# A change to a kernel

A Trainium2 kernel in raw Bass. Each change is traced through the code before it is run; then its result is given, and at the end why.

## The inputs

From the reference program:

~~~python
D_MODEL = 1024
BATCH = 1
SEQ = 2048
DEPTH = 2
N_MIXERS = 3
HEAD_DIM = 64
N_HEADS = D_MODEL // HEAD_DIM
MIX_WIDTH = N_HEADS * HEAD_DIM
Q_BLOCK = 128
ROPE_THETA = 10000.0
NEG_INF = -1e30
PLE_DIM = 256
MAX_POS_OFFSET = 4096
DEEPNORM_ALPHA = (2 * DEPTH) ** 0.25
DEEPNORM_BETA = (8 * DEPTH) ** -0.25
LN_EPS = 1e-5
RMS_EPS = 1e-6
SWA_WINDOW = 128
SWA_KV_HEADS = 4
SWA_GROUP = N_HEADS // SWA_KV_HEADS
SWA_KV = SWA_KV_HEADS * HEAD_DIM
SWA_IN = MIX_WIDTH + 2 * SWA_KV + MIX_WIDTH
MLA_Q_LORA = 384
MLA_KV_LORA = 256
MLA_NOPE = 64
MLA_ROPE = 32
MLA_V = 64
MLA_IN = MLA_Q_LORA + MLA_KV_LORA + MLA_ROPE + MIX_WIDTH
NSA_KV_GROUPS = 4
NSA_GROUP = N_HEADS // NSA_KV_GROUPS
NSA_KV = NSA_KV_GROUPS * HEAD_DIM
CMP_BLOCK = 32
CMP_STRIDE = 16
SEL_BLOCK = 64
N_SEL = 8
SEL_Q_BLOCK = 32
SEL_FORCE = 1e9
NSA_WINDOW = 512
PHI_HIDDEN = 256
NSA_IN = MIX_WIDTH + 6 * NSA_KV + 3 * N_HEADS + MIX_WIDTH
kernel_name = 'hybrid_swa_mla_nsa_deepnorm'
def setup_inputs(seed: int = 0) -> dict:
    key = jax.random.key(seed)
    ks = list(jax.random.split(key, 40))
    def nrm(shape, scale):
        return jax.random.normal(ks.pop(), shape, jnp.float32) * scale
    def gain(shape):
        return 1.0 + nrm(shape, 0.02)
    x = nrm((BATCH, SEQ, D_MODEL), 1.0)
    p = nrm((DEPTH, BATCH, SEQ, PLE_DIM), 1.0)
    positions = (jax.random.randint(ks.pop(), (BATCH, 1), 0, MAX_POS_OFFSET, dtype=jnp.int32)
                 + jnp.arange(SEQ, dtype=jnp.int32)[None, :]).astype(jnp.int32)
    return {
        'x': x,
        'p': p,
        'positions': positions,
        'w_out': nrm((DEPTH, MIX_WIDTH, D_MODEL), MIX_WIDTH ** -0.5 * DEEPNORM_BETA),
        'ln_g': gain((DEPTH, D_MODEL)),
        'ln_b': nrm((DEPTH, D_MODEL), 0.02),
        'pe_gate': nrm((DEPTH, D_MODEL, D_MODEL), D_MODEL ** -0.5),
        'pe_proj': nrm((DEPTH, PLE_DIM, D_MODEL), PLE_DIM ** -0.5),
        'l0_w_in': nrm((D_MODEL, SWA_IN), D_MODEL ** -0.5),
        'l0_sinks': nrm((N_HEADS,), 0.5),
        'l1_w_in': nrm((D_MODEL, MLA_IN), D_MODEL ** -0.5),
        'l1_q_norm': gain((MLA_Q_LORA,)),
        'l1_kv_norm': gain((MLA_KV_LORA,)),
        'l1_w_uq': nrm((MLA_Q_LORA, N_HEADS * (MLA_NOPE + MLA_ROPE)), MLA_Q_LORA ** -0.5),
        'l1_w_ukv': nrm((MLA_KV_LORA, N_HEADS * (MLA_NOPE + MLA_V)), MLA_KV_LORA ** -0.5),
        'l2_w_in': nrm((D_MODEL, NSA_IN), D_MODEL ** -0.5),
        'l2_cmp_pos': nrm((CMP_BLOCK, HEAD_DIM), 0.1),
        'l2_phi_k1': nrm((CMP_BLOCK * HEAD_DIM, PHI_HIDDEN), (CMP_BLOCK * HEAD_DIM) ** -0.5),
        'l2_phi_k2': nrm((PHI_HIDDEN, HEAD_DIM), PHI_HIDDEN ** -0.5),
        'l2_phi_v1': nrm((CMP_BLOCK * HEAD_DIM, PHI_HIDDEN), (CMP_BLOCK * HEAD_DIM) ** -0.5),
        'l2_phi_v2': nrm((PHI_HIDDEN, HEAD_DIM), PHI_HIDDEN ** -0.5),
        'l3_w_in': nrm((D_MODEL, SWA_IN), D_MODEL ** -0.5),
        'l3_sinks': nrm((N_HEADS,), 0.5),
    }
def setup_inputs(seed=0):
    import zlib
    import numpy as np
    out = dict(_drawn_inputs(seed))
    spreads = {}
    factors = {'l0_sinks': 8.0, 'l1_q_norm': 8.0, 'l1_kv_norm': 8.0, 'l1_w_uq': 3.231}
    for name, (base, spread) in spreads.items():
        noise = np.random.default_rng([zlib.crc32(name.encode()), seed]).standard_normal(out[name].shape)
        drawn = base * np.exp(spread * noise) if base else spread * noise
        out[name] = __import__('jax').numpy.asarray(drawn.astype(out[name].dtype))
    for name, factor in factors.items():
        out[name] = (out[name] * factor).astype(out[name].dtype)
    return out
~~~

## The kernel

This version passes the check below. Parts that the changes do not touch are left out, as marked.

~~~python
import numpy as np
import concourse.bass as bass
from concourse import mybir
from concourse.alu_op_type import AluOpType as ALU
ACT = mybir.ActivationFunctionType
AX = mybir.AxisListType
F32 = mybir.dt.float32
F32R = mybir.dt.float32r
BF16 = mybir.dt.bfloat16
I32 = mybir.dt.int32
P = 128
D_MODEL = 1024
SEQ = 2048
DEPTH = 2
HEADS = 16
HEAD_DIM = 64
KV_HEADS = 4
GROUP = HEADS // KV_HEADS
# ... lines 19 to 23 left out
ALPHA = (2 * DEPTH) ** 0.25
LN_EPS = 1e-5
RMS_EPS = 1e-6
THETA = 10000.0
TC = 512
NTC = SEQ // TC
NB = SEQ // P
KD = D_MODEL // P
# ... lines 32 to 35 left out
def wait(eng, sem, value):
    if isinstance(value, int) and value <= 0:
        return
    eng.wait_ge(sem, value)
# ... lines 40 to 49 left out
def bcast(row, n):
    return row.partition_broadcast(n)
def tile_of(parts, i, tok):
    return (parts[:, i, tok] if isinstance(i, int) else parts[:, bass.ds(i, 1), tok].rearrange(
        "p o t -> p (o t)")).bitcast(F32)
class Scope:
    def __init__(self, nc, ctx, name):
        self.nc, self.ctx, self.name, self.sems = nc, ctx, name, []
        ctx.callback(self.close)
    def close(self):
        for sem in self.sems:
            self.nc.gpsimd.sem_clear(sem)
            self.nc.release_semaphore(sem)
    def sb(self, name, shape, dt=F32):
        return self.ctx.enter_context(self.nc.sbuf_tensor(f"{self.name}_{name}", shape, dt))
    def ps(self, name, shape, dt=F32):
        return self.ctx.enter_context(self.nc.psum_tensor(f"{self.name}_{name}", shape, dt))
    def sem(self, name):
        sem = self.nc.alloc_semaphore(f"{self.name}_{name}")
        if not name.split("_")[-1].startswith("stored"):
            self.sems.append(sem)
        return sem
def fill_constants(pool, consts, filled):
    n = 0
    for name, value in (("ident", 0.0), ("ident_b", 0.0), ("ones", 1.0), ("causal_t", 0.0), ("prev_t", 0.0),
# ... lines 75 to 81 stand in the diff
    for name in ("ident", "ident_b"):
        select(consts[name][:], ALU.not_equal, 1.0, 1, [[-1, P]])
    select(consts["causal_t"][:], ALU.is_ge, BIG, -1, [[0, GROUP], [1, P]])
    select(consts["prev_t"][:], ALU.is_gt, BIG, 1, [[0, GROUP], [-1, P]])
    select(consts["causal_q"][:], ALU.is_ge, BIG, 1, [[-1, P]])
    select(consts["window_q"][:, 0:P], ALU.is_gt, BIG, -1, [[1, P]])
    select(consts["window_q"][:, P:2 * P], ALU.is_ge, BIG, 1, [[-1, P]])
def gemm_phase(nc, consts, name, xs, w, segments, tables=None, v=None, prep=None, stats=None, key_rope=None,
               constants=False):
    from contextlib import ExitStack
    with ExitStack() as ctx:
        s = Scope(nc, ctx, name)
        pairs = sum(n for _, n, _ in segments)
        kinds = {kind for kind, _, _ in segments}
        kcs = [xs[0][1], xs[-1][1]]
        small = kcs[0] < KD
        hi, lo, pieces = [], [], []
# ... lines 99 to 107 left out
        hi, lo = [hi[0], hi[-1]], [lo[0], lo[-1]]
# ... lines 109 to 137 left out
        banks = [[s.ps(f"bank{b}{t}", [P, TC]) for t in range(NTC)] for b in range(2)]
        x_in = [s.sem(f"x_in{b}") for b in range(nx)]
        x_hi, x_lo = s.sem("x_hi"), s.sem("x_lo")
        w_in = [s.sem(f"w_in{b}") for b in range(2)]
        w_hi_ok = [s.sem(f"w_hi_ok{b}") for b in range(2)]
        w_lo_ok = [s.sem(f"w_lo_ok{b}") for b in range(2)]
        product = s.sem("product")
        bank_free = [s.sem(f"bank_free{b}") for b in range(2)]
        sets = 2 if small else 1
        making = tables is not None and "positions" in tables
        if tables:
            cos, sin = s.sb("cos", [P, SEQ]), s.sb("sin", [P, SEQ])
            temps = [[s.sb(f"t{n}{r}", [P, TC]) for n in "abcd"] for r in range(sets if "rope" in kinds else 1)]
# ... lines 151 to 168 stand in the diff
            prod, part = rings[0][1][0][:, 0, :], rings[0][1][0][:, 1, :]
        if "split" in kinds:
            out_h = [s.sb(f"out_h{b}", [P, SEQ], F32R) for b in range(2)]
            out_l = [s.sb(f"out_l{b}", [P, SEQ], F32R) for b in range(2)]
        if stats:
            square = s.sb("square", [P, TC])
            n_rows = len({row for g in stats["rows"].values() for row, _ in g if row is not None})
            sums = [s.sb(f"sums{r}", [P, SEQ]) for r in range(n_rows)]
            squared, added, sums_zero, row_sum, row_out, row_stored = (
                s.sem(n) for n in ("squared", "added", "sums_zero", "row_sum", "row_out", "row_stored"))
            row_items = [(r, t) for t in range(NTC) for r in range(n_rows)]
        if prep:
# ... lines 181 to 183 left out
            work = [s.sb(f"work{n}", [P, cols]) for n in range(1 if prep["kind"] == "divide" else 3)]
            fold_in, fold_steps, fold_root, fold_done, fold_stored = (
                s.sem(n) for n in ("fold_in", "fold_steps", "fold_root", "fold_done", "fold_stored"))
            if prep["kind"] == "divide":
                nf = 3
                factor = [s.sb(f"factor{b}", [P, 2, TC]) for b in range(nf)]
                factor_in = [s.sem(f"factor_in{b}") for b in range(nf)]
            else:
                n_fac = 2 if prep["kind"] == "layer" else 1
                chunk_fac = [[sig[:, 2 * b + n, :] for n in range(n_fac)] for b in range(2)] if "gate" in kinds else [
                    [s.sb(f"fac{b}{n}", [P, TC]) for n in range(n_fac)] for b in range(2)]
                factor_in = [s.sem(f"factor_in{b}") for b in range(2)]
                gain = s.sb("gain", [P, kcs[0]])
                bias = s.sb("bias", [P, kcs[0]]) if prep["kind"] == "layer" else None
                gain_in, x_centred = s.sem("gain_in"), s.sem("x_centred")
            x_scaled = s.sem("x_scaled")
# ... lines 200 to 208 stand in the diff
            kc_v = kcs[0]
            v_parts = -(-v_cols // TC)
            v_n = v_cols // v_parts
# ... lines 212 to 220 left out
            v_in, v_w_hi, v_w_lo, v_prod, v_hi, v_ready = (
                s.sem(n) for n in ("v_in", "v_w_hi", "v_w_lo", "v_prod", "v_hi", "v_ready"))
            v_stored = [s.sem(f"v_stored{b}") for b in range(2)]
            v_items = [(h, b) for h in range(v_parts) for b in range(NB)]
        if key_rope:
# ... lines 226 to 231 left out
            kr_in, kr_steps, kr_stored = (s.sem(n) for n in ("kr_in", "kr_steps", "kr_stored"))
        if constants:
            filled = s.sem("filled")
        block = ctx.enter_context(nc.Block())
        starts = [sum(n for _, n, _ in segments[:g]) for g in range(len(segments))]
        def stores_of(g):
            kind, n, _ = segments[g]
            sems = seg_sems[g]
            if kind == "rope":
# ... lines 241 to 247 stand in the diff
            return segments[g][0] if segments[g][0] in ("rope", "split") else "whole"
        def each_pair(eng, body, first_tables):
            for g, (kind, n, _) in enumerate(segments):
                end = g == len(segments) - 1
                def one(li, g=g, n=n, end=end):
                    follows = not (end and isinstance(li, int) and li == n - 1)
                    if isinstance(li, int) and li == 0 and eng is not nc.sync:
                        before = [h for h in range(g) if staging(h) == staging(g) or (making and g == tables_at)]
                        for sem, value in stores_of(before[-1]) if before else ():
                            eng.wait_ge(sem, value)
# ... lines 258 to 269 left out
        def _(sp):
# ... lines 271 to 324 left out
            if tables and not making:
                for tile, src in ((cos, tables["src"][0]), (sin, tables["src"][1])):
                    sp.dma_start(tile[:], src).then_inc(tab_in, 16)
# ... lines 328 to 337 stand in the diff
                    for tile, dst in ((cos, tables["dst"][0]), (sin, tables["dst"][1])):
                        sp.dma_start(dst, tile[:]).then_inc(tab_stored, 16)
            def body(g, li, i, follows):
                kind, _, arg = segments[g]
# ... lines 342 to 351 left out
                for b in range(2):
                    for t in range(NTC):
                        n = li * 8 + b * 4 + t
                        m = li * 4 + t
                        tok = slice(t * TC, (t + 1) * TC)
                        if kind == "resid":
                            wait(sp, sems["ready"], n)
                            sp.dma_start(old[:], arg["old"].rearrange("(r p) t -> r p t", p=P)[i * 2 + b, :, tok]
                                         ).then_inc(sems["old"], 16)
# ... lines 361 to 371 stand in the diff
                                sp.dma_start(arg["dst"][q][li * 2 + b], tile[:].bitcast(F32)
                                             ).then_inc(sems[f"stored{b}"], 16)
                        elif kind == "rope" and b == 1:
                            sp.wait_ge(sems["ready"], m + 1)
                            for h in range(2):
                                for q in range(2):
                                    sp.dma_start(arg["dst"][q][h, li, :, tok],
                                                 rope_out[t % sets][2 * h + q][:].bitcast(F32)
                                                 ).then_inc(sems[f"stored{t % sets}"], 16)
# ... lines 381 to 410 left out
        def _(act):
# ... lines 412 to 422 left out
            for n, (x, t, k, width) in enumerate(pieces):
                raw, high = ready_of(n), at_piece(hi, pieces[n])
# ... lines 425 to 444 left out
            def table_sines():
                for t in range(NTC if making else 0):
                    tok = slice(t * TC, (t + 1) * TC)
                    act.wait_ge(tab_args, t + 1)
                    act.activation(sin[:, tok], td[:], ACT.Sin)
                    act.activation(cos[:, tok], ta[:], ACT.Sin).then_inc(tab_done, 1)
            def body(g, li, i, follows):
                kind, _, arg = segments[g]
                sems = seg_sems[g]
                for b in range(2):
                    for t in range(NTC):
                        n = li * 8 + b * 4 + t
                        m = li * 4 + t
# ... lines 458 to 475 stand in the diff
                        elif kind == "split":
                            if t == 0:
                                wait(act, sems[f"stored{b}"], li * 32)
                            act.copy(out_h[b][:, t * TC:(t + 1) * TC], banks[b][t][:]).then_inc(sems["hi"], 1)
                        elif kind == "gate" and b == 0:
                            wait(act, sems["prod"], 0 if isinstance(li, int) and li == 0 else m - 3)
                            act.activation(sig[:, t, :], banks[0][t][:], ACT.Sigmoid).then_inc(sems["sig"], 1)
                        elif kind == "rope" and b == 1:
                            wait(act, sems[f"stored{t % sets}"], (li * (NTC // sets) + t // sets) * 64)
                            act.wait_ge(sems["sum_a"], m + 1)
                            act.copy(rope_out[t % sets][0][:], temps[t % sets][0][:]).then_inc(sems["hi_a"], 1)
                            act.wait_ge(sems["sum_b"], m + 1)
                            act.copy(rope_out[t % sets][2][:], temps[t % sets][2][:]).then_inc(sems["hi_b"], 1)
# ... lines 489 to 507 left out
        def _(dve):
# ... lines 509 to 513 left out
            def fold_factors():
                count = 0
                def step(op):
                    nonlocal count
                    op.then_inc(fold_steps, 1)
                    count += 1
                    dve.wait_ge(fold_steps, count)
# ... lines 521 to 541 left out
            def scale(n, x, t, k, width):
                if not prep or x != 0 or prep["kind"] == "divide":
                    return
                if prep["kind"] == "layer":
                    dve.wait_ge(x_centred, own[n] + 1)
                    raw = ready_of(n)
                else:
# ... lines 549 to 551 left out
                    raw = raw_of(n)
# ... lines 553 to 556 left out
            def lower(n, x, t, k, width):
                dve.wait_ge(x_hi, n + 1)
                low, high = at_piece(lo, pieces[n]), at_piece(hi, pieces[n]).bitcast(F32)
                raw = ready_of(n)
# ... lines 561 to 586 left out
            def table_angles():
# ... lines 588 to 592 left out
                def step(op):
                    nonlocal count
                    op.then_inc(tab_steps, 1)
                    count += 1
                    dve.wait_ge(tab_steps, count)
# ... lines 598 to 604 stand in the diff
                    step(vec.tensor_scalar(tb[:], tb[:], magic, None, ALU.subtract))
                    step(vec.scalar_tensor_tensor(tc_[:], tb[:], -c1, ang, ALU.mult, ALU.add))
                    step(vec.scalar_tensor_tensor(tc_[:], tb[:], -c2, tc_[:], ALU.mult, ALU.add))
                    step(vec.scalar_tensor_tensor(tc_[:], tb[:], -c3, tc_[:], ALU.mult, ALU.add))
                    if t:
                        dve.wait_ge(tab_done, t)
                    step(vec.tensor_scalar(td[:], tc_[:], 3.1415925, -3.1415925, ALU.min, ALU.max))
                    step(vec.scalar_tensor_tensor(tb[:], td[:], -1.0, td[:], ALU.mult, ALU.max))
                    assert count == TAB_STEPS * (t + 1)
                    vec.tensor_scalar(ta[:], tb[:], -1.0, float(np.pi / 2), ALU.mult, ALU.add).then_inc(tab_args, 1)
                dve.wait_ge(tab_done, NTC)
            def rotate(sems, i, m, t):
                a, c = banks[0][t], banks[1][t]
                tok = slice(t * TC, (t + 1) * TC)
                dve.wait_ge(product, product_of(i, 1, t) + 1)
                wait(dve, sems["ready"], m - (sets - 1))
# ... lines 621 to 625 left out
            def lower_parts(sems, m, t):
# ... lines 627 to 630 left out
                vec.tensor_tensor(out[3][:], second[:], out[2][:].bitcast(F32), ALU.subtract
                                  ).then_inc(sems["ready"], 1)
            def body(g, li, i, follows):
                kind, _, arg = segments[g]
                sems = seg_sems[g]
                for b in range(2):
                    for t in range(NTC):
                        n = li * 8 + b * 4 + t
                        m = li * 4 + t
# ... lines 640 to 647 stand in the diff
                        elif kind == "split":
                            dve.wait_ge(sems["hi"], n + 1)
                            vec.tensor_tensor(out_l[b][:, tok], banks[b][t][:], out_h[b][:, tok].bitcast(F32),
                                              ALU.subtract).then_inc(sems["ready"], 1)
                            dve.wait_ge(sems["ready"], n + 1)
                            dve.sem_inc(bank_free[b], 1)
# ... lines 654 to 662 stand in the diff
                        elif kind == "gate" and b == 1:
                            dve.wait_ge(sems["sig"], m + 1)
                            dve.wait_ge(product, product_of(i, 1, t) + 1)
                            wait(dve, sems["part"], m)
                            vec.tensor_tensor(prod[:], banks[1][t][:], sig[:, t, :], ALU.mult
                                              ).then_inc(sems["prod"], 1)
                            dve.wait_ge(sems["prod"], m + 1)
                            dve.sem_inc(bank_free[0], 1)
                            dve.sem_inc(bank_free[1], 1)
                            wait(dve, sems["ready"], m)
                            vec.tensor_tensor(part[:], prod[:], tile_of(lo[0], i, tok), ALU.add
                                              ).then_inc(sems["part"], 1)
# ... lines 675 to 697 left out
        def _(pe):
            def body(i):
# ... lines 700 to 702 left out
                for b, t in order:
# ... lines 704 to 706 left out
                    tok = slice(t * TC, (t + 1) * TC)
# ... lines 708 to 719 left out
            if v:
                pe.wait_ge(v_w_lo, 2 if shared else 1)
                for n, (h, blk) in enumerate(v_items):
# ... lines 723 to 727 left out
                    tok = slice(blk * P, (blk + 1) * P)
# ... lines 729 to 744 left out
                    nc.tensor.matmul(banks[0][n % 4][0:1, :], consts["ones"][:, 0:1],
                                     sums[r][:, t * TC:(t + 1) * TC], start=True, stop=True).then_inc(row_sum, 1)
        @block.gpsimd
        def _(pool):
# ... lines 749 to 755 left out
            if prep and prep["kind"] in ("divide", "layer"):
                for n, (x, t, k, width) in enumerate(pieces):
                    if x != 0:
                        continue
                    raw, scaled = raw_of(n), ready_of(n)
# ... lines 761 to 771 left out
            if key_rope:
                count = 0
                def step(op):
                    nonlocal count
                    op.then_inc(kr_steps, 1)
                    count += 1
                    pool.wait_ge(kr_steps, count)
# ... lines 779 to 785 left out
            def body(g, li, i, follows):
                kind, _, arg = segments[g]
                sems = seg_sems[g]
                for b in range(2):
                    for t in range(NTC):
                        n = li * 8 + b * 4 + t
                        m = li * 4 + t
                        tok = slice(t * TC, (t + 1) * TC)
                        if kind == "resid":
# ... lines 795 to 801 stand in the diff
                                               ).then_inc(added, 1)
                        elif kind == "raw":
                            row = stats["rows"][g][li * 2 + b][0]
                            pool.wait_ge(squared, n + 1)
                            if row is None:
                                pool.sem_inc(added, 1)
                            else:
                                pool.tensor_tensor(sums[row][:, tok], sums[row][:, tok], square[:], ALU.add
                                                   ).then_inc(added, 1)
# ... lines 811 to 818 stand in the diff
                            pool.wait_ge(sems["steps"], m * 4 + 2)
                            pool.tensor_tensor(x1_cos[:], x1_cos[:], x2_sin[:], ALU.subtract
                                               ).then_inc(sems["sum_a"], 1)
                            pool.wait_ge(sems["steps"], m * 4 + 4)
                            pool.tensor_tensor(x2_cos[:], x2_cos[:], x1_sin[:], ALU.add).then_inc(sems["sum_b"], 1)
            if stats and "raw" in kinds:
                for li in range(segments[0][1]):
# ... lines 826 to 830 left out
def attention_phase(nc, consts, name, cfg):
    from contextlib import ExitStack
    with ExitStack() as ctx:
# ... lines 834 to 844 left out
        k_lo = [s.sb(f"kl{b}", [kr, kw], F32R) for b in range(2)]
        vals = [s.sb(f"v{b}", [P, vb, P], F32R) for b in range(2)]
        prob = [s.sb(f"p{b}", [P, TC]) for b in range(3)]
# ... lines 848 to 853 stand in the diff
        m_t = s.sb("m_t", [blocks, P], F32R)
        o_low = s.sb("o_low", [HEAD_DIM, TC])
        o_sum = [s.sb(f"o_sum{b}", [HEAD_DIM, TC]) for b in range(2)]
        den_row = [s.sb(f"den_row{b}", [1, TC]) for b in range(2)]
        gate = [s.sb(f"gate{b}", [HEAD_DIM, TC]) for b in range(2)]
        o_out = [s.sb(f"o_out{b}", [HEAD_DIM, TC]) for b in range(2)]
        if sinks is not None:
            sink_q, sink_t = s.sb("sink_q", [P, GROUP]), s.sb("sink_t", [blocks, 1])
            sink_e = s.sb("sink_e", [blocks, P])
            sink_in, sink_e_ok, sink_e_stored = s.sem("sink_in"), s.sem("sink_e_ok"), s.sem("sink_e_stored")
# ... lines 864 to 867 left out
        den_ps = s.ps("den", [P, TC])
        ld_a, ld_b, mrow = ([s.sem(f"{n}{b}") for b in range(2)] for n in ("load_a", "load_b", "max_row"))
        gate_in, stored, den_stored = ([s.sem(f"{n}{b}") for b in range(2)]
                                       for n in ("gate_in", "stored", "den_stored"))
        (const_ok, scores, probs, p_hi_ok, p_lo_ok, summed, weighed, mx_prod, mx_done, m_done, m_turned,
# ... lines 873 to 878 stand in the diff
        ns = [len(x) for x in steps]
        ni = [len(x) for x in items]
        def step0(it, b):
            return it * sum(ns) + (ns[0] if b else 0)
        def chunk0(it, b):
            return it * 2 * chunks + b * chunks
# ... lines 885 to 897 left out
        def sums(it, b, k):
            return it * (upto[0][-1] + upto[1][-1]) + (upto[0][-1] if b else 0) + upto[b][k + 1]
        def sums_using(it, b, k):
            return sums(it, b, k + 1 if steps[b][k]["first"] and not alone(steps[b][k]) else k)
        last_step = [[max(k for k, st in enumerate(steps[b]) if st["chunk"] == c) for c in range(chunks)]
# ... lines 903 to 912 left out
        def is_first(it, b):
            return isinstance(it, int) and it == 0 and b == 0
# ... lines 915 to 1016 left out
        def _(pe):
            def mm(out, lhs, rhs, start, stop):
                return nc.tensor.matmul(out, lhs, rhs, start=start, stop=stop)
# ... lines 1020 to 1039 left out
            def turn(it, b):
                pe.wait_ge(m_done, unit(it, b) + 1)
                nc.tensor.transpose(mx_ps[0][0:blocks, 0:P], m_all[:], consts["ident"][:]).then_inc(m_turned, 1)
            def weigh(it, b, k):
# ... lines 1044 to 1047 left out
                if st["first"] and not (is_first(it, b) and c < 2):
                    pe.wait_ge(sum_ok, chunk0(it, b) + c - 1)
                if k == 0:
                    pe.wait_ge(ld_b[b], 16 * cfg["n_load_b"] * (it + 1))
                v = vals[b][:, st["v"], :]
                out = o_ps[c % 2][:, off:TC]
                mm(out, v, p_hi[buf(b, k)][:, off:TC], st["first"], False)
# ... lines 1055 to 1065 stand in the diff
                for e in late_chunk(it, b, k, lag + 1):
                    denominator(*e)
            for n in range(ni[0]):
# ... lines 1069 to 1107 left out
        def _(act):
            def sink_exp(it, b):
# ... lines 1110 to 1114 left out
                if not is_first(it, b):
# ... lines 1116 to 1118 left out
            def low_half(it, b, c):
                n = chunk0(it, b) + c
                act.wait_ge(weighed, step0(it, b) + last_step[b][c] + 1)
# ... lines 1122 to 1127 stand in the diff
                    act.wait_ge(den_stored[c % 2], 16 * (it * chunks + (chunks // 2 if b else 0) + c // 2))
# ... lines 1129 to 1134 stand in the diff
            sink_exp(0, 0)
            def body(it):
                for b in range(2):
                    follows = b == 0 or not (isinstance(it, int) and it == its - 1)
                    for k, st in enumerate(steps[b]):
# ... lines 1140 to 1143 left out
                        if e:
                            act.wait_ge(p_lo_ok, count(e))
                            act.wait_ge(summed, sums_using(*e))
# ... lines 1147 to 1159 left out
        def _(dve):
# ... lines 1161 to 1191 left out
            def negate(it, b):
                u = unit(it, b)
                dve.wait_ge(m_turned, u + 1)
                if not is_first(it, b):
                    dve.wait_ge(mrow[1 - b], 16 * (it + 1 if b else it))
# ... lines 1197 to 1202 stand in the diff
                if not (is_first(it, b) and c < 2):
                    dve.wait_ge(gated, n - 1)
                vec.tensor_tensor(o_sum[c % 2][:], o_ps[c % 2][0:HEAD_DIM, :], o_low[:], ALU.add
# ... lines 1206 to 1211 stand in the diff
            gather(0, 0)
            negate(0, 0)
            def body(it):
# ... lines 1215 to 1238 left out
        def _(pool):
# ... lines 1240 to 1244 left out
            def out_gate(it, b, c):
# ... lines 1246 to 1248 left out
                if not (is_first(it, b) and c < 2):
                    pool.wait_ge(stored[c % 2], 16 * (it * chunks + (chunks // 2 if b else 0) + c // 2))
                pool.tensor_tensor(o_out[c % 2][:], o_sum[c % 2][:], gate[c % 2][:], ALU.mult).then_inc(gated, 1)
# ... lines 1252 to 1254 left out
            def body(it):
                for b in range(2):
                    for k, st in enumerate(steps[b]):
                        n = step0(it, b) + k
                        c, off = st["chunk"], st["off"]
# ... lines 1260 to 1266 stand in the diff
                            if off:
                                pool.tensor_tensor(mine[:, 0:off], prob[buf(b, k - 1)][:, 0:off], zeros[:, 0:off],
                                                   ALU.add).then_inc(summed, 1)
                            pool.tensor_tensor(mine[:, both], prob[buf(b, k - 1)][:, both], prob[buf(b, k)][:, both],
                                               ALU.add).then_inc(summed, 1)
                        elif not st["first"]:
                            pool.wait_ge(summed, sums(it, b, k - 1))
                            pool.tensor_tensor(mine[:, both], mine[:, both], prob[buf(b, k)][:, both], ALU.add
                                               ).then_inc(summed, 1)
# ... lines 1276 to 1279 left out
def swa_config(q, k, v, gates, out, dens, sinks, sink_exps):
# ... lines 1281 to 1283 left out
        st, it = [], []
# ... lines 1285 to 1295 left out
    def tok(b):
# ... lines 1297 to 1318 left out
    return dict(rows=HEAD_DIM, q_cols=SEQ * GROUP // 2, k_cols=(half_b + 1) * P, v_blocks=half_b + 1,
# ... lines 1320 to 1322 left out
                gate=lambda it, b, c, tile: tile[:].rearrange("d (j t) -> d j t", j=GROUP),
                gate_src=lambda it, b, c: heads(gates, it, b, c), dst=lambda it, b, c: heads(out, it, b, c),
                q_view=lambda tile, c, off: tile.rearrange("r (j t) -> r j t", j=GROUP)[:, :, c * P:(c + 1) * P],
                split=lambda bank: bank.rearrange("p (j t) -> p j t", j=GROUP),
# ... lines 1327 to 1333 left out
def mla_config(q_nope, q_rope, k_nope, k_rope, v, gates, out, dens):
# ... lines 1335 to 1363 left out
    return dict(rows=NOPE + ROPE, q_cols=SEQ, k_cols=SEQ, v_blocks=NB, scale=MLA_SCALE, iterations=HEADS // 2,
# ... lines 1365 to 1367 left out
                gate=lambda it, b, c, tile: tile[:],
# ... lines 1369 to 1374 left out
def build(nc, a, out):
    from contextlib import ExitStack
    ctx = ExitStack()
    with ctx:
        def dram(name, shape, dt=F32):
            return nc.dram_tensor(f"scratch_{name}", shape, dt, kind="Internal").ap()
# ... lines 1381 to 1387 stand in the diff
        def spread(rows):
            n, t = rows.shape
            cols = n * t // P
            return rows.rearrange("n (q c) -> (n q) c", c=cols)
        def close_layer(layer, x, attn, sources, dst):
            summed, sums = dram(f"sum{layer}", [D_MODEL, SEQ]), dram(f"sums{layer}", [2, SEQ])
            inv = dram(f"inv{layer}", [HEADS, SEQ])
            gemm_phase(nc, consts, f"wo{layer}", [(attn, KD, False)], [a[f"w_out{layer}_{b}"] for b in range(2)],
# ... lines 1396 to 1398 left out
                       stats=dict(rows={0: [(0, False), (1, True)]}, adds=2 * KD * NTC, last_adds=True, dst=sums))
# ... lines 1400 to 1413 left out
        gemm_phase(nc, consts, "in0", [(a["x"], KD, True)], [a["w_in0_0"], a["w_in0_1"]],
                   [("silu", 2, dict(dst=z0[0:4 * P])), ("rope", 4, dict(dst=q0)), ("rope", 1, dict(dst=k0)),
                    ("silu", 2, dict(dst=z0[4 * P:]))],
                   tables=dict(positions=a["positions"], freq=a["freq0"], at=1), v=(a["w_v0"], KV_HEADS * HEAD_DIM, v0), constants=True)
# ... lines 1418 to 1424 left out
        gemm_phase(nc, consts, "in1", [(x1, KD, False)], [a["w_in1_0"], a["w_in1_1"]],
                   [("raw", len(latent) // 2, dict(dst=c1)), ("silu", 4, dict(dst=z1))],
                   tables=dict(positions=a["positions"], freq=a["freq1"], at=1, dst=mla_tables),
                   stats=dict(rows={0: latent}, adds=len(latent) * NTC, last_adds=False,
# ... lines 1429 to 1445 left out
def lay_out(x, p, positions, w_out, ln_g, ln_b, pe_gate, pe_proj, l0_w_in, l0_sinks, l1_w_in, l1_q_norm,
# ... lines 1447 to 1449 left out
    for n, e in enumerate(exps):
        a[f"freq{n}"] = np.tile(np.power(np.float32(THETA), -e), P // len(e)).astype(np.float32)[:, None]
# ... lines 1452 to 1501 left out
~~~

## The check

Each version is built for the chip and then run in the instruction-level simulator with its race detector on. The run must end, and the outputs must be finite and agree with the reference within bounds. A version can fail by a data race, a semaphore race, a deadlock, NaN or inf, wrong values, a read of memory that it has not written, or a refusal by the build. The simulator fills memory that was never written with NaN and refuses most reads of bytes that still belong to an earlier tile.

## Change 1, to the kernel above

~~~diff
--- before.py
+++ after.py
@@ -75,7 +75,8 @@
                         ("causal_q", 0.0), ("window_q", 0.0)):
         pool.memset(consts[name][:], value).then_inc(filled, 1)
         n += 1
-    pool.wait_ge(filled, n)
+    pool.memset(consts["ones_r"][:].bitcast(F32), 1.0).then_inc(filled, 1)
+    pool.wait_ge(filled, n + 1)
     def select(tile, op, fill, step, pattern):
         pool.affine_select(out=tile, in_=tile, compare_op=op, fill=fill, base=0, pattern=pattern,
                            channel_multiplier=step)
@@ -151,18 +152,17 @@
             ta, tb, tc_, td = temps[0]
             tab_in = s.sem("tab_in")
         if making:
-            freq, pos_raw = s.sb("freq", [P, 1]), s.sb("pos_raw", [P, TC], I32)
+            freq = s.sb("freq", [P, 1])
             pos_in, freq_in, tab_steps, tab_args, tab_done, tab_stored = (
                 s.sem(n) for n in ("pos_in", "freq_in", "tab_steps", "tab_args", "tab_done", "tab_stored"))
         if "rope" in kinds:
             rope_out = [[s.sb(f"rope{r}{n}", [P, TC], F32R) for n in range(4)] for r in range(sets)]
         if kinds & {"raw", "silu", "resid", "gate"}:
-            out_f = s.sb("out_f", [P, TC])
+            out_f = [s.sb(f"out_f{b}", [P, TC]) for b in range(2)]
         if kinds & {"silu", "gate"}:
             sig = s.sb("sig", [P, NTC, TC] if "gate" in kinds else [P, 1, TC])
         if making:
-            pos, ang = (out_f[:], sig[:, 0, :]) if "silu" in kinds else (
-                s.sb(n, [P, TC])[:] for n in ("pos", "ang"))
+            pos, ang, pos_raw = out_f[0][:], sig[:, 0, :], out_f[1][:].bitcast(I32)
         if "resid" in kinds:
             old = s.sb("old", [P, TC])
         if "gate" in kinds:
@@ -200,9 +200,9 @@
             own = [sum(1 for q in pieces[:n] if q[0] == 0) for n in range(len(pieces) + 1)]
         seg_sems = [{n: s.sem(f"seg{g}_{n}") for n in {
             "rope": ("steps", "sum_a", "sum_b", "hi_a", "hi_b", "ready") + ("stored0", "stored1")[:sets],
-            "raw": ("ready", "stored"), "silu": ("sig", "ready", "stored"),
-            "split": ("hi", "ready", "stored0", "stored1"), "resid": ("old", "ready", "stored"),
-            "gate": ("sig", "prod", "part", "ready", "stored")}[kind]}
+            "raw": ("ready", "stored0", "stored1"), "silu": ("sig", "ready", "stored0", "stored1"),
+            "split": ("hi", "ready", "stored0", "stored1"), "resid": ("old", "ready", "stored0", "stored1"),
+            "gate": ("sig", "prod", "part", "ready", "stored0", "stored1")}[kind]}
             for g, (kind, _, _) in enumerate(segments)]
         if v:
             v_src, v_cols, v_dst = v
@@ -241,7 +241,7 @@
                 return [(sems[f"stored{r}"], 64 * NTC * n // sets) for r in range(sets)]
             if kind == "split":
                 return [(sems[f"stored{b}"], 32 * n) for b in range(2)]
-            return [(sems["stored"], 16 * NTC * n * (1 if kind == "gate" else 2))]
+            return [(sems[f"stored{b}"], 16 * NTC // 2 * n * (1 if kind == "gate" else 2)) for b in range(2)]
         tables_at = tables["at"] if making else next(
             (g for g, (kind, _, _) in enumerate(segments) if kind == "rope"), None)
         def staging(g):
@@ -328,10 +328,12 @@
             def table_traffic():
                 if not making:
                     return
+                for sem, value in stores_of(tables_at - 1):
+                    sp.wait_ge(sem, value)
                 for t in range(NTC):
                     if t:
                         sp.wait_ge(tab_steps, TAB_STEPS * (t - 1) + 1)
-                    sp.dma_start(pos_raw[:], bcast(tables["positions"][t * TC:(t + 1) * TC], P)
+                    sp.dma_start(pos_raw, bcast(tables["positions"][t * TC:(t + 1) * TC], P)
                                  ).then_inc(pos_in, 16)
                 if "dst" in tables:
                     sp.wait_ge(tab_done, NTC)
@@ -361,11 +363,11 @@
                         if kind in ("raw", "silu", "resid"):
                             sp.wait_ge(sems["ready"], n + 1)
                             sp.dma_start(arg["dst"].rearrange("(r p) t -> r p t", p=P)[li * 2 + b, :, tok],
-                                         out_f[:]).then_inc(sems["stored"], 16)
+                                         out_f[t % 2][:]).then_inc(sems[f"stored{t % 2}"], 16)
                         elif kind == "gate" and b == 1:
                             sp.wait_ge(sems["ready"], m + 1)
                             sp.dma_start(arg["dst"].rearrange("(r p) t -> r p t", p=P)[li, :, tok],
-                                         out_f[:]).then_inc(sems["stored"], 16)
+                                         out_f[t % 2][:]).then_inc(sems[f"stored{t % 2}"], 16)
                         elif kind == "split" and t == NTC - 1:
                             sp.wait_ge(sems["ready"], n + 1)
                             for q, tile in ((0, out_h[b]), (1, out_l[b])):
@@ -458,18 +460,18 @@
                         if kind in ("raw", "silu", "split") or (kind == "gate" and b == 0):
                             act.wait_ge(product, product_of(i, b, t) + 1)
                         if kind == "raw":
-                            wait(act, sems["stored"], n * 16)
+                            wait(act, sems[f"stored{t % 2}"], (li * 4 + b * 2 + t // 2) * 16)
                             if stats and g in stats["rows"]:
                                 wait(act, added, n)
-                            act.copy(out_f[:], banks[b][t][:]).then_inc(sems["ready"], 1)
+                            act.copy(out_f[t % 2][:], banks[b][t][:]).then_inc(sems["ready"], 1)
                             act.wait_ge(sems["ready"], n + 1)
                             act.sem_inc(bank_free[b], 1)
                             if stats and g in stats["rows"]:
-                                act.activation(square[:], out_f[:], ACT.Square).then_inc(squared, 1)
+                                act.activation(square[:], out_f[t % 2][:], ACT.Square).then_inc(squared, 1)
                         elif kind == "resid":
                             act.wait_ge(sems["ready"], n + 1)
                             wait(act, added, n * 2)
-                            act.activation(square[:], out_f[:], ACT.Square).then_inc(squared, 1)
+                            act.activation(square[:], out_f[t % 2][:], ACT.Square).then_inc(squared, 1)
                         elif kind == "silu":
                             wait(act, sems["ready"], n)
                             act.activation(sig[:, 0, :], banks[b][t][:], ACT.Sigmoid).then_inc(sems["sig"], 1)
@@ -598,7 +600,7 @@
                 dve.wait_ge(freq_in, 16)
                 for t in range(NTC):
                     dve.wait_ge(pos_in, 16 * (t + 1))
-                    step(vec.tensor_copy(pos, pos_raw[:]))
+                    step(vec.tensor_copy(pos, pos_raw))
                     step(vec.tensor_scalar(ang, pos, freq[:], None, ALU.mult))
                     step(vec.tensor_scalar(tb[:], ang, float(1 / two_pi), None, ALU.mult))
                     step(vec.tensor_scalar(tb[:], tb[:], magic, None, ALU.add))
@@ -640,8 +642,8 @@
                         tok = slice(t * TC, (t + 1) * TC)
                         if kind == "silu":
                             dve.wait_ge(sems["sig"], n + 1)
-                            wait(dve, sems["stored"], n * 16)
-                            vec.tensor_tensor(out_f[:], banks[b][t][:], sig[:, 0, :], ALU.mult
+                            wait(dve, sems[f"stored{t % 2}"], (li * 4 + b * 2 + t // 2) * 16)
+                            vec.tensor_tensor(out_f[t % 2][:], banks[b][t][:], sig[:, 0, :], ALU.mult
                                               ).then_inc(sems["ready"], 1)
                             dve.wait_ge(sems["ready"], n + 1)
                             dve.sem_inc(bank_free[b], 1)
@@ -654,9 +656,9 @@
                         elif kind == "resid":
                             dve.wait_ge(product, product_of(i, b, t) + 1)
                             dve.wait_ge(sems["old"], (n + 1) * 16)
-                            wait(dve, sems["stored"], n * 16)
+                            wait(dve, sems[f"stored{t % 2}"], (li * 4 + b * 2 + t // 2) * 16)
                             wait(dve, added, n * 2)
-                            vec.scalar_tensor_tensor(out_f[:], old[:], float(ALPHA), banks[b][t][:],
+                            vec.scalar_tensor_tensor(out_f[t % 2][:], old[:], float(ALPHA), banks[b][t][:],
                                                      ALU.mult, ALU.add).then_inc(sems["ready"], 1)
                             dve.wait_ge(sems["ready"], n + 1)
                             dve.sem_inc(bank_free[b], 1)
@@ -795,7 +797,7 @@
                             (row_s, _), (row_q, _) = stats["rows"][g]
                             wait(pool, added, n * 2)
                             pool.wait_ge(sems["ready"], n + 1)
-                            pool.tensor_tensor(sums[row_s][:, tok], sums[row_s][:, tok], out_f[:], ALU.add
+                            pool.tensor_tensor(sums[row_s][:, tok], sums[row_s][:, tok], out_f[t % 2][:], ALU.add
                                                ).then_inc(added, 1)
                             pool.wait_ge(squared, n + 1)
                             pool.tensor_tensor(sums[row_q][:, tok], sums[row_q][:, tok], square[:], ALU.add
@@ -811,8 +813,8 @@
                                 pool.wait_ge(added, n + 1)
                         elif kind == "gate" and b == 1:
                             pool.wait_ge(sems["part"], m + 1)
-                            wait(pool, sems["stored"], m * 16)
-                            pool.tensor_tensor(out_f[:], part[:], tile_of(hi[0], i, tok), ALU.add
+                            wait(pool, sems[f"stored{t % 2}"], (li * 2 + t // 2) * 16)
+                            pool.tensor_tensor(out_f[t % 2][:], part[:], tile_of(hi[0], i, tok), ALU.add
                                                ).then_inc(sems["ready"], 1)
                         elif kind == "rope" and b == 1:
                             x1_cos, x2_sin, x2_cos, x1_sin = temps[t % sets]
@@ -848,6 +850,7 @@
         p_hi = [s.sb(f"ph{b}", [P, TC], F32R) for b in range(3)]
         p_lo = [s.sb(f"pl{b}", [P, TC], F32R) for b in range(3)]
         acc = [s.sb(f"acc{b}", [P, TC]) for b in range(2)]
+        acc_hi, acc_lo = s.sb("acc_hi", [P, TC], F32R), s.sb("acc_lo", [P, TC], F32R)
         n_mx = cfg["max_cols"]
         zeros = s.sb("zeros", [P, TC if any(st["first"] and st["last"] for st in steps[0]) else P])
         mx, m_all = s.sb("mx", [P, n_mx]), s.sb("m_all", [P, blocks])
@@ -873,6 +876,7 @@
          m_t_ok, low_ok, sum_ok, den_ok, row_ok, gated) = (s.sem(n) for n in (
              "const_ok", "scores", "probs", "p_hi_ok", "p_lo_ok", "summed", "weighed", "mx_prod", "mx_done",
              "m_done", "m_turned", "m_t_ok", "low_ok", "sum_ok", "den_ok", "row_ok", "gated"))
+        acc_hi_ok, acc_lo_ok = s.sem("acc_hi_ok"), s.sem("acc_lo_ok")
         if pad:
             pad_ok = s.sem("pad_ok")
         block = ctx.enter_context(nc.Block())
@@ -1055,11 +1059,11 @@
                 mm(out, v, p_lo[buf(b, k)][:, off:TC], False, st["last"]).then_inc(weighed, 1)
             def denominator(it, b, c):
                 n = chunk0(it, b) + c
-                pe.wait_ge(summed, sums(it, b, last_step[b][c]))
+                pe.wait_ge(acc_lo_ok, n + 1)
                 if not (is_first(it, b) and c == 0):
                     pe.wait_ge(row_ok, n)
-                mm(den_ps[0:1, :], consts["ones"][:, 0:1], acc[c % 2][:], True, True
-                   ).then_inc(den_ok, 1)
+                mm(den_ps[0:1, :], consts["ones_r"][:, 0:1], acc_hi[:], True, False)
+                mm(den_ps[0:1, :], consts["ones_r"][:, 0:1], acc_lo[:], False, True).then_inc(den_ok, 1)
             def follow_up(it, b, k):
                 for e in late_step(it, b, k, lag):
                     weigh(*e)
@@ -1122,6 +1126,12 @@
                 if not (is_first(it, b) and c == 0):
                     act.wait_ge(sum_ok, n)
                 act.copy(o_low[:], o_ps[c % 2][HEAD_DIM:P, :]).then_inc(low_ok, 1)
+            def sum_high(it, b, c):
+                n = chunk0(it, b) + c
+                act.wait_ge(summed, sums(it, b, last_step[b][c]))
+                if not (is_first(it, b) and c == 0):
+                    act.wait_ge(den_ok, n)
+                act.copy(acc_hi[:], acc[c % 2][:]).then_inc(acc_hi_ok, 1)
             def denominators(it, b, c):
                 act.wait_ge(den_ok, chunk0(it, b) + c + 1)
                 if not (is_first(it, b) and c < 2):
@@ -1129,6 +1139,7 @@
                 act.copy(den_row[c % 2][:], den_ps[0:1, :]).then_inc(row_ok, 1)
             def follow_up(it, b, k):
                 for e in late_chunk(it, b, k, lag):
+                    sum_high(*e)
                     low_half(*e)
                 for e in late_chunk(it, b, k, lag + 2):
                     denominators(*e)
@@ -1197,6 +1208,11 @@
                     if sinks is not None:
                         dve.wait_ge(sink_e_ok, u)
                 vec.tensor_scalar(m_t[:], mx_ps[0][0:blocks, 0:P], -1.0, None, ALU.mult).then_inc(m_t_ok, 1)
+            def sum_low(it, b, c):
+                n = chunk0(it, b) + c
+                dve.wait_ge(acc_hi_ok, n + 1)
+                vec.tensor_tensor(acc_lo[:], acc[c % 2][:], acc_hi[:].bitcast(F32), ALU.subtract
+                                  ).then_inc(acc_lo_ok, 1)
             def finish(it, b, c):
                 n = chunk0(it, b) + c
                 dve.wait_ge(low_ok, n + 1)
@@ -1206,6 +1222,7 @@
                                   ).then_inc(sum_ok, 1)
             def follow_up(it, b, k):
                 for e in late_chunk(it, b, k, lag):
+                    sum_low(*e)
                     finish(*e)
             for n in range(ni[0]):
                 item(0, 0, n)
@@ -1260,7 +1277,7 @@
                         pool.wait_ge(probs, n + 1)
                         mine, both = acc[c % 2], slice(off, TC)
                         if (alone(st) or st["second"]) and not (is_first(it, b) and c < 2):
-                            pool.wait_ge(den_ok, chunk0(it, b) + c - 1)
+                            pool.wait_ge(acc_lo_ok, chunk0(it, b) + c - 1)
                         if alone(st):
                             pool.tensor_tensor(mine[:], prob[buf(b, k)][:], zeros[:], ALU.add).then_inc(summed, 1)
                         elif st["second"]:
@@ -1381,7 +1398,7 @@
         def parts(name, shape):
             return [dram(f"{name}_hi", shape), dram(f"{name}_lo", shape)]
         consts = {}
-        for n, shape, dt in (("ident", [P, P], F32), ("ident_b", [P, P], BF16), ("ones", [P, P], F32),
+        for n, shape, dt in (("ident", [P, P], F32), ("ident_b", [P, P], BF16), ("ones", [P, P], F32), ("ones_r", [P, 1], F32R),
                              ("causal_t", [P, GROUP, P], BF16), ("prev_t", [P, GROUP, P], BF16),
                              ("causal_q", [P, P], BF16), ("window_q", [P, 2 * P], BF16)):
             consts[n] = ctx.enter_context(nc.sbuf_tensor(f"const_{n}", shape, dt))
~~~

### Trace

1. Inventory of the diff.
- `fill_constants`: a memset of `ones_r` viewed as F32; `filled` now counts to n + 1.
- Gemm allocation: `pos_raw` loses its tile. `out_f` becomes two tiles. With `making`, `pos` is `out_f[0]`, `ang` is `sig[:, 0, :]`, and `pos_raw` is `out_f[1]` as I32.
- `seg_sems` and `stores_of`: `stored` becomes `stored0` and `stored1`.
- `table_traffic`: SP first waits for `stores_of(tables_at - 1)`, then loads positions into `out_f[1]`.
- SP stores, ACT raw and resid, DVE silu and resid, Pool resid and gate: all index `out_f[t % 2]`.
- Attention: new `acc_hi`, `acc_lo`, `acc_hi_ok`, `acc_lo_ok`; the denominator becomes two F32R matmuls; Pool waits on `acc_lo_ok` in place of `den_ok`.
- Constants: `ones_r`, [P, 1] F32R.

2. Store counts. For raw, silu and resid the wait is `(li * 4 + b * 2 + t // 2) * 16`.
- li 0, b 0, t 0 and 1: 0, so no wait. t 2 and 3: 16, one earlier store from that tile.
- li 0, b 1, t 3: (2 + 1) * 16 = 48. Earlier stores from `out_f[1]` are (b0,t1), (b0,t3), (b1,t1), three in all.
- li 1, b 0, t 0: 64, four earlier stores.

Gate: `(li * 2 + t // 2) * 16`; at li 1, t 0 that is 32, after two stores. `stores_of` for n = 2 silu pairs gives 16 * 4 // 2 * 2 * 2 = 128 per tile, and eight stores of 16 make 128. The values agree. Each semaphore has one store outstanding at a wait, because the next writer of that tile needs the full count first.

3. Does a resid reader lose its tile? Pool reads `out_f[t % 2]` and increments `added`. ACT squares it, and Pool increments `added` again after `squared`. DVE's `wait(dve, added, n * 2)` covers every earlier element before either tile is rewritten. This stays tighter than two buffers need. In gate, `out_f` is read by the store alone, so `stored0/1` suffices.

4. Positions in "in0". Segment 0 is silu with two pairs, and `at=1`. The readers of `out_f[1]` there are only its stores. The new loop `for sem, value in stores_of(tables_at - 1)` waits for 128 on both. Later trips wait for `tab_steps` at `TAB_STEPS * (t - 1) + 1`, which is the completion of `step(vec.tensor_copy(pos, pos_raw))` of trip t - 1: t = 1 needs 1, and t = 3 needs 2 * TAB_STEPS + 1. So the load of trip t cannot overtake the copy of t - 1. The silu segment at g = 3 writes `out_f` from DVE, after DVE's own table work. Nothing remains open for "in0".

5. Positions in "in1". Segment 0 is `raw`, with `stats=dict(rows={0: latent}, ...)`, and `at=1` again. This phase has a second reader of `out_f`, on ACT:
`act.copy(out_f[t % 2][:], banks[b][t][:]).then_inc(sems["ready"], 1)`, then the wait and `act.sem_inc(bank_free[b], 1)`, then `act.activation(square[:], out_f[t % 2][:], ACT.Square).then_inc(squared, 1)`.

Does anything order the Square before SP's position load? Take N as the number of raw elements. The last one is b = 1, t = 3, so its tile is `out_f[1]`, exactly the new `pos_raw`.
- The copy waits for `added` at N - 1, so squares 0 to N - 2 have finished.
- The copy raises `ready` to N. From there two chains part. ACT runs the last Square and raises `squared`. SP passes `sems["ready"], n + 1`, stores `out_f[1]`, and `stored1` reaches its total.
- SP enters `table_traffic`, waits for `stored0` and `stored1`, and issues `sp.dma_start(pos_raw, ...)`, a write of all 128 partitions by 2048 bytes of `out_f[1]`.

The stored semaphores are raised by SP's stores, which depend on `ready` only. Neither `squared` nor `added` is in those waits. The Square reads the same bytes the DMA writes, with no edge between them. That the store takes longer than the Square is timing, not an order.

6. Could another edge cover it? Before the change, `pos_raw` was its own tile and the position load touched nothing shared. The write of `pos` to `out_f` was DVE's. An order from ACT to DVE, whether from weight rounding or elsewhere, would protect DVE alone; it does not come back to SP before the first load, since at t = 0 the load has no `tab_steps` wait. The row sums hang on `added`, but the printed PE code for them stands at the end of its block. Lines 258 to 269 and 342 to 351 are left out, so an SP wait there cannot be excluded. None is printed that names `squared` or `added` on SP. The hazard stands.

7. Attention, `acc_hi` and `acc_lo` reuse. ACT writes `acc_hi` for chunk n after `den_ok` reaches n, so matmuls through chunk n - 1 are done. DVE writes `acc_lo` after `acc_hi_ok` at n + 1, which inherits that order. PE waits for `acc_lo_ok` at n + 1, which covers both halves. Pool rewrites `acc[c % 2]` after `acc_lo_ok` at n - 1, meaning chunk n - 2 was read by both ACT and DVE. These closings are sound.

8. Is there a cycle? ACT runs `sum_high` at lag and the row copy at lag + 2; PE runs the denominator at lag + 1. Let chunk 15 end at step X, chunk 16 at X + 1 (a lone first block of the next head), and chunk 14 at X - 2. `sum_high(16)` at X + 1 + lag needs the denominator of 15, which PE issues at that same step and which needs `row_ok` 15. That is the row copy of chunk 14, at X + lag on ACT, one step earlier. It moves. Three chunk ends on consecutive steps would lock, but the visible window shape gives two steps per block apart from the lone one. The step lists themselves are left out.

9. Operands. `acc_hi` comes from an ACT copy with F32R output and `acc_lo` from a DVE subtract with F32R output, both [P, 512] in SBUF. The output is 512 fp32 in one bank, with start then stop in order on PE. `ones_r` is filled before `pool.wait_ge(filled, n + 1)`; 1.0 is exact when rounded. A high-plus-low split keeps the sum accurate. Attention grows by 4 KiB per partition; the whole total cannot be formed from printed lines.

10. Weighing. The count changes and the denominator split hold. The fault met first is in "in1": the last ACT Square reads `out_f[1]` while SP's position DMA may write it, and the added waits cover stores only. The missing order exists on every schedule, so the race detector should report it. The residual doubt is the left-out SP lines, and after that space. The forecast is a data race.

Verdict before the run: it fails with a data race (chance of passing: 22 in 100).

### Result

The version failed with a data race.

~~~text
RaceCondition: Single-core race (core 0)
WRITE(in1_out_f1) without proper synchronization with prior op READ(in1_out_f1) which is Activation instruction #800, but this WRITE is only synchronized with Activation instructions through #799. The current op is SDMA packets on HWDGE queue of SP (qSPDynamicHW) engines 0,1,2,3,4,5,6,7,8,9,10,11,12,13,14,15 (#725 on engine 0).
Prior Instruction I-10061 : ACT Activation out=[dt.float32@in1_square_set:[[512, 128], [1, 512]]] in=[dt.float32@in1_out_f1_set:[[512, 128], [1, 512]], 0, 1, 0] func=ActivationFunctionType.Square  update:S[in1_squared]++1
Current Instruction I-9715 :  SP DMACopy wait:S[in1_seg0_stored1]>=192 out=[dt.int32@in1_out_f1_set:[[512, 128], [1, 512]]] in=[dt.int32@in_positions_set:[[0, 128], [1, 512]]] queue=qSPDynamicHW mode=Copy oob_is_err=True cce_op=AluOpType.bypass single_packet=False ant_dge_precooked=True  update:S[in1_pos_in]+=16
~~~

## Trying a fix

Step 5 already found this fault. I-9715 is the position load into `in1_out_f1`, waiting for `stored1` at 192; I-10061, Activation #800, is the last Square. The repair is to make SP wait for `squared` at 24, three pairs of eight, before the load.

~~~diff
--- before.py
+++ after.py
@@ -331,4 +331,6 @@
                 for sem, value in stores_of(tables_at - 1):
                     sp.wait_ge(sem, value)
+                if stats and tables_at - 1 in stats["rows"]:
+                    sp.wait_ge(squared, segments[tables_at - 1][1] * 2 * NTC)
                 for t in range(NTC):
                     if t:
~~~

The raw segment raises `squared` once per element, so 3 * 2 * 4 = 24 includes the last Square, and the silu segment never raises it. That Square needs nothing further from SP, so no cycle should arise. "in0" has no `stats` and is unchanged, and no space is added. What remains is a later fault hidden behind this one, in the second attention or the closing phases, whose step lists are partly left out. A pass is likely. Chance of passing: 87 in 100.

The patched version passed the check.

The pass confirms that a wait on `squared` at 24 supplies the missing order and meets no deadlock in the simulator; the patched version was not run on a chip. The patch cures the fault. It gives up the overlap of the first position load with the last Square, and keeps every part of the change. "in0" has no `stats`, so its code is unchanged. No other printed place needs the wait.

## Why change 1 failed

Completed stores do not order a different reader of the same tile: both hang on `ready`, on separate branches. This follows from the message and the code. Before the change `pos_raw` had its own tile, so no such order was needed.

On a chip. The engines are ordered only by semaphores, so the overlap is allowed. A whole store and a DMA's latency lie between, so wrong data is unlikely. Whether the last row's square is used depends on unprinted `latent`; not run.

The trace in hindsight. The forecast was right. Step 5 decided it, and it holds, as does its count of squares that have finished. Step 6 left open an SP wait in lines 258 to 269 or 342 to 351; the result settles that none orders this pair. Step 8 rested on left-out step lists, and step 9 left the space total unformed. The patched version keeps the attention part and the allocations unchanged, so neither the suspected cycle nor lack of space fails the check.

To carry over. When a staging tile gets a new writer, list every reader of its last contents, not just the stores, and find an order from the last read of each to that write. For a DMA that overwrites what another engine's compute instruction read, the order must reach the issuing engine before it issues, by a direct wait or through a chain of waits.
